# A change to a kernel

A Trainium2 kernel in Tile for eight cores. Each change is traced through the code before it is run; then its result is given, and at the end why.

## The inputs

From the reference program:

~~~python
D_MODEL = 2048
BATCH = 1
SEQ = 128
DEPTH = 1
DEC_BATCH = 1
DEC_SEQ = 512
PAST_LEN = 256
GRID_W = 64
N_HEADS_A = 8
HEAD_K = 128
HEAD_V = 128
WIDTH_A = N_HEADS_A * HEAD_V
N_GROUPS_B = 8
GROUP_C = 128
WIDTH_B = N_GROUPS_B * GROUP_C
MIX_WIDTH = WIDTH_A + WIDTH_B
SGU_CHUNK = 128
DELTA_CHUNK = 64
SHORT_CONV = 5
FFN_CONV = 3
D_FF = 5632
N_MOD = 6
EPS = 1e-6
QK_WIDTH = N_HEADS_A * HEAD_K
QKV_WIDTH = 2 * QK_WIDTH + WIDTH_A
IN_OFFSETS = (QKV_WIDTH, QKV_WIDTH + WIDTH_A, QKV_WIDTH + WIDTH_A + 2 * N_HEADS_A,
              QKV_WIDTH + WIDTH_A + 4 * N_HEADS_A, QKV_WIDTH + WIDTH_A + 4 * N_HEADS_A + WIDTH_B)
P_IN = QKV_WIDTH + WIDTH_A + 4 * N_HEADS_A + 2 * WIDTH_B
kernel_name = "hybrid_gdn_gmlp_flow_step"
_first_inputs = setup_float32
_narrow_inputs = setup_float32
~~~

The reference program's inputs, by name, type and shape, before any split over the cores:

~~~text
x_prompt: bfloat16 [1, 128, 2048]
x_sample: bfloat16 [1, 512, 2048]
state_fwd: bfloat16 [1, 1, 8, 128, 128]
state_bwd: bfloat16 [1, 1, 8, 128, 128]
c: bfloat16 [1, 2048]
c_ctx: bfloat16 [2048]
w_ada: bfloat16 [1, 2048, 12288]
b_ada: bfloat16 [1, 12288]
norm1_w: bfloat16 [1, 2048]
w_in: bfloat16 [1, 2048, 6176]
conv_a_w: bfloat16 [1, 1, 5, 3072]
a_log: bfloat16 [1, 2, 8]
dt_bias: bfloat16 [1, 2, 8]
gdn_norm_w: bfloat16 [1, 128]
sgu_norm_w: bfloat16 [1, 1024]
sgu_w: bfloat16 [1, 8, 128, 128]
sgu_b: bfloat16 [1, 8, 128]
w_out: bfloat16 [1, 2048, 2048]
norm2_w: bfloat16 [1, 2048]
w_up: bfloat16 [1, 2048, 11264]
ffn_conv_w: bfloat16 [1, 3, 3, 11264]
ffn_conv_b: bfloat16 [1, 11264]
w_down: bfloat16 [1, 5632, 2048]
final_norm_w: bfloat16 [2048]
~~~

## The kernel

This version passes the check below. Parts that the changes do not touch are left out, as marked.

~~~python
from collections import deque
import ml_dtypes
import numpy as np
import concourse.bass as bass
from concourse import mybir
F32 = mybir.dt.float32
BF = mybir.dt.bfloat16
A = mybir.AluOpType
AF = mybir.ActivationFunctionType
AX = mybir.AxisListType.X
SP = {mybir.EngineType.SP}
ALLC = ("core_a", "core_b", "hbm")
GROUPS = [list(range(8))]
D = 2048
KT = 16
EPS = 1e-6
FF = 704
LEVELS = (1, 2, 4, 8, 16, 32, 64)
FILL = (3, 3, 4, 4, 4, 4, 4)
def input_shard_spec():
    return {
        "c": (None, ALLC),
        "c_ctx": (ALLC,),
        "w_ada": (None, ALLC, None),
        "state_fwd": (None, None, ALLC, None, None),
        "state_bwd": (None, None, ALLC, None, None),
        "a_log": (None, None, ALLC),
        "dt_bias": (None, None, ALLC),
        "sgu_norm_w": (None, ALLC),
        "sgu_w": (None, ALLC, None, None),
        "sgu_b": (None, ALLC, None),
        "w_down": (None, ALLC, None),
        "norm2_w": (None, ALLC),
        "final_norm_w": (ALLC,),
    }
def _consts():
    n = np.arange(128)
    p, f = n[:, None], n[None, :]
    ident = (p == f).astype(np.float32)
    cum = np.stack([(p <= f), (p >= f)], 1).astype(np.float32)
    big = np.float32(1e30)
# ... lines 42 to 50 left out
    mk = []
    for m in LEVELS:
        full = (p // (2 * m) == f // (2 * m)) & ((p // m) % 2 == 0) & ((f // m) % 2 == 1)
        odd = full.reshape(128, 64 // m, 2, m)[:, :, 1].reshape(128, 64)
# ... lines 55 to 57 left out
    mk = np.stack(mk, 1).astype(np.float32)
    ca = np.concatenate([ident, np.ones((128, 128), np.float32)], 1)
    cb = np.concatenate([cum.reshape(128, -1), neg.reshape(128, -1), mk.reshape(128, -1)], 1)
    return ca.astype(ml_dtypes.bfloat16), cb.astype(ml_dtypes.bfloat16)
def kernel(tc, ins, outs):
    nc = tc.nc
    te, ve, se, po, sy = nc.tensor, nc.vector, nc.scalar, nc.gpsimd, nc.sync
    def exchange(out, src, stream=None, **pat):
        with tc.collective(replica_groups=GROUPS, shared_outs=[out], sems=1, stream=stream) as cc:
            (recv,) = cc.sems
            inc = cc.remote_dma_broadcast_einops(out, src, remote_sem=recv, **pat)
            cc.wait_inc(recv, inc, acquire=[out])
    def gather(out, src, pattern="R p f -> S p R f", stream=None):
        exchange(out, src, stream, repeat=pattern)
    def alltoall(out, src, pattern="R p S f -> S p R f", stream=None):
        exchange(out, src, stream, rearrange=pattern)
    pid = nc.partition_id()
    ca_np, cb_np = _consts()
    ca_d = nc.inline_tensor(ca_np, name="csta")
# ... lines 77 to 83 left out
    def at(kb, shape, dt, name, bufs=1):
        return bg.tile(shape, dt, name=name, offset=int(kb * 1024), bufs=bufs)
    def bank(tag="f", dt=F32):
        return psp.tile([128, 512 if dt == F32 else 1024], dt, name="ps_" + tag, tag=tag)
    ca = per.tile([128, 256], BF, name="ca")
    sy.dma_start(out=ca[:], in_=ca_d[:, :])
    ident, ones = ca[:, 0:128], ca[:, 128:256]
    stA, stB, stC, stD = (per.tile([128, 128], BF, name="st" + n) for n in "ABCD")
    for st_ in (stB, stA, stD, stC):
        ve.memset(st_[:], 0.0)
    def rows(ap):
        return ap.rearrange("(a p) -> a p", p=128)
    se.dma_start(out=stB[0:2, :], in_=rows(ins["c_ctx"][:]))
    se.dma_start(out=stB[2:4, :], in_=rows(ins["c"][0, :]))
    se.dma_start(out=stA[0:96, :], in_=rows(ins["b_ada"][0, :]))
    se.dma_start(out=stA[96:112, :], in_=rows(ins["norm1_w"][0, :]))
    se.dma_start(out=stA[112:114, :], in_=rows(ins["norm2_w"][0, :]))
    se.dma_start(out=stA[114:116, :], in_=rows(ins["final_norm_w"][:]))
# ... lines 102 to 106 left out
    wab = per.tile([128, KT, 32], BF, name="wab")
    NCB = 256 + 512 + 7 * 128
    cb = per.tile([128, NCB], BF, name="cb")
# ... lines 110 to 112 left out
    adb = per.tile([128, 2, 2], BF, name="adb")
# ... lines 114 to 116 left out
    st0 = per.tile([128, 2, 128], BF, name="st0")
    sguw = per.tile([128, 128], BF, name="sguw")
    sgub = per.tile([1, 128], BF, name="sgub")
    snw = per.tile([128, 128], BF, name="snw")
    xo = per.tile([128, 5, 256], BF, name="xo")
    ada2 = [at(56 + 8 * q, [128, 2, 2048], BF, f"ada2_{q}") for q in range(4)]
    wo = at(100, [128, KT, 256], BF, "wo")
    def load_x(i):
        sy.dma_start(out=xt[i][:], in_=ins["x_prompt"][0] if i == 0 else ins["x_sample"][0, (i - 1) * 128 : i * 128, :])
    def load_w(dst, col):
        sy.dma_start(out=dst, in_=w_in[:, :, bass.ds(col + pid * 128, 128)])
    mhalf = per.tile([128, 1], F32, name="mhalf")
    po.memset(mhalf[:], -0.5)
    epst = per.tile([128, 1], F32, name="epst")
    po.memset(epst[:], EPS)
    def rsqrt(out, src):
        return po.tensor_tensor(out, src, mhalf[0 : out.shape[0], :].to_broadcast([out.shape[0], out.shape[-1]]), op=A.pow)
    def rsqrt_act(out, src, scale):
        return se.activation(out, src, AF.Abs_reciprocal_sqrt, scale=scale, bias=epst[0 : out.shape[0], :])
    with tc.manual_schedule(engines=SP):
        for i in range(4):
# ... lines 138 to 141 left out
    pB = bank("f", BF)
    te.transpose(pB[:, 0:128], stB[:], ident)
    csil = per.tile([128, 2, 2], BF, name="csil")
    se.activation(csil[:].rearrange("p k v -> p v k"), pB[:, 0:4].rearrange("p (v k) -> p v k", v=2), AF.Silu)
    pA = bank("f", BF)
    te.transpose(pA[:, 0:128], stA[:], ident)
    colA = per.tile([128, 128], F32, name="colA")
    mods = per.tile([128, 96, 2], F32, name="mods")
    def ada_mm(wtile, lo, n, pm):
        for t in range(n):
            for k in range(2):
                te.matmul(
                    pm[:, (lo + t) * 2 : (lo + t) * 2 + 2],
                    lhsT=wtile[:, k, t * 128 : (t + 1) * 128],
                    rhs=csil[:, k, :],
                    start=k == 0,
                    stop=k == 1,
                )
    def mod_sum(lo, n, rec):
        o = mods[:, lo : lo + n].rearrange("p t v -> p (t v)")
        ve.tensor_reduce(o, rec.rearrange("p r f -> p f r"), axis=AX, op=A.add)
        ve.tensor_tensor(
            mods[:, lo : lo + n],
            mods[:, lo : lo + n],
            colA[:, lo : lo + n].unsqueeze(2).to_broadcast([128, n, 2]),
            op=A.add,
        )
    ssx = per.tile([128, 6], F32, name="ssx")
    rsx = per.tile([128, 6], F32, name="rsx")
    hT = at(0, [128, KT, 640], BF, "hT")
    hflat = hT[:].rearrange("p k t -> p (k t)")
    def ss_act(i, a, b, c):
        se.activation(hflat[:, i * D + a : i * D + b], xt[i][:, a:b], AF.Square, accum_out=ssx[:, c : c + 1])
    def ss_dve(i, a, b, c):
        ve.scalar_tensor_tensor(
            hflat[:, i * D + a : i * D + b], xt[i][:, a:b], 1.0, xt[i][:, a:b], A.mult, A.mult, accum_out=ssx[:, c : c + 1]
        )
    def rstd_x(i):
        ve.tensor_scalar(rsx[:, i : i + 1], ssx[:, i : i + 1], 1.0 / D, EPS, A.mult, A.add)
        rsqrt(rsx[:, i : i + 1], rsx[:, i : i + 1])
    def scale_x(i):
        ve.tensor_scalar(xt[i][:], xt[i][:], rsx[:, i : i + 1], None, A.mult)
    first = per.tile([1, 1], BF, name="first")
    first_f = per.tile([1, 1], F32, name="first_f")
    a1 = per.tile([128, 16, 2], F32, name="a1")
# ... lines 187 to 189 left out
    with tc.manual_schedule(engines={mybir.EngineType.DVE, mybir.EngineType.Activation}):
        ve.tensor_copy(first[:], ca[0:1, bass.ds(pid, 1)])
        ss_act(0, 0, D, 0)
        ss_dve(1, 0, D, 1)
# ... lines 194 to 273 left out
    CH = (1, 4, 2, 3, 0)
    GR = ((0, 2), (2, 4), (4, 5))
# ... lines 276 to 279 left out
    ZT = []
# ... lines 281 to 291 left out
    XX = at(47.5, [128, 5, 2, 256], BF, "XX")
# ... lines 293 to 295 left out
    def small(name, dt=F32, shape=(128, 5, 2)):
        return per.tile(list(shape), dt, name=name)
    zm = per.tile([128, 7, 2, 128], BF, name="zm")
    wabs = per.tile([128, KT, 4], BF, name="wabs")
    abt = per.tile([128, 5, 4], F32, name="abt")
# ... lines 301 to 306 left out
    E = per.tile([128, 5, 4, 128], BF, name="E")
    colB = per.tile([128, 16], F32, name="colB")
    gnw = per.tile([128, 1], F32, name="gnw")
# ... lines 310 to 318 left out
    ja = per.tile([128, 128], BF, name="ja")
    jk = per.tile([128, 128], BF, name="jk")
    colC = per.tile([128, 110], F32, name="colC")
    i32 = per.tile([128, 32], BF, name="i32")
    m2 = per.tile([128, 128], F32, name="m2")
    mo = per.tile([128, 4, 2, 2], F32, name="mo")
    a2 = per.tile([128, 2, 2], F32, name="a2")
    sg = per.tile([128, 5, 128], BF, name="sg")
    gsv = at(149, [128, 5, 128], BF, "gsv")
    uT = at(150.25, [128, 640], BF, "uT")
    sst = per.tile([128, 5], F32, name="sst")
    rsv = per.tile([128, 5], F32, name="rsv")
    ssr = per.tile([128, 8, 5], F32, name="ssr")
    swT = per.tile([128, 128], BF, name="swT")
    obT = per.tile([128, 640], BF, name="obT")
    svn = at(152.75, [128, 5, 128], BF, "svn")
    idf = per.tile([128, 128], F32, name="idf")
    sso = per.tile([128, 5], F32, name="sso")
    rso = per.tile([128, 5], F32, name="rso")
    oaS = [per.tile([128, n], BF, name=f"oaS{n}") for n in (384, 256)]
    og = per.tile([128, 5, 128], BF, name="og")
    Sb = per.tile([128, 2, 4, 128], BF, name="Sb")
    sto = per.tile([128, 2, 128], BF, name="sto")
    xoT = at(42.25, [128, 2, 640], BF, "xoT")
    nth = [0]
    def scratch():
        nth[0] += 1
        return at(44 + nth[0] % 3, [128, 256], F32, f"th{nth[0]}")
    def silu2(dst, src, n):
        for a in range(0, n, 256):
            b = min(n, a + 256)
            th = scratch()
            se.activation(th[:, 0 : b - a], src[:, a:b], AF.Tanh, scale=0.5)
            ve.scalar_tensor_tensor(dst[:, a:b], th[:, 0 : b - a], 1.0, src[:, a:b], A.add, A.mult)
    fills = deque()
    def fill(n):
        while n > 0 and fills:
            fills.popleft()()
            n -= 1
    def fill_project(w, evac_s, evac_p):
        box = {}
        def sample(k):
            if k == 0:
                box["s"] = bank("f")
            for kk in (k, k + 1):
                te.matmul(
                    box["s"][:], lhsT=w[:, kk, :], rhs=hT[:, kk, 128:640], start=kk == 0, stop=kk == KT - 1
                )
            if k == KT - 2:
                evac_s(box["s"][:])
        def prompt(k):
            if k == 0:
                box["p"] = bank("f")
            for kk in range(k, k + 8):
                te.matmul(
                    box["p"][:, 0:128], lhsT=w[:, kk, :], rhs=hT[:, kk, 0:128], start=kk == 0, stop=kk == KT - 1
                )
            if k == KT - 8:
                evac_p(box["p"][:, 0:128])
        fills.extend([lambda k=k: sample(k) for k in range(0, KT, 2)])
        fills.extend([lambda k=k: prompt(k) for k in range(0, KT, 8)])
    def fill_tokmajor(w, evac):
        box = {}
        def piece(i, k):
# ... lines 383 to 392 left out
            if k == 8 and i == 0:
                evac(slice(0, 1), p[:, 0:128])
        fills.extend([lambda i=i, k=k: piece(i, k) for i in (1, 2, 3, 4, 0) for k in (0, 8)])
    def conv_in(j):
        fill_project(
            wq[:, j],
            lambda p: se.copy(xpad[:, j, 134:646], p),
            lambda p: ve.tensor_copy(xpad[:, j, 2:130], p),
        )
    def conv5(dst, i, j):
        off = 0 if i == 0 else 132 + (i - 1) * 128
        for s in range(5):
            te.matmul(
                dst, lhsT=xpad[:, j, off + s : off + s + 128], rhs=dconv[:, j * 5 + s, :], start=s == 0, stop=s == 4
            )
    def cols(ap, m, par):
        return ap.rearrange("p (b t m) -> p b t m", t=2, m=m)[:, :, par, :]
    def cols2(ap, m, par):
        return ap.rearrange("p d (b t m) -> p d b t m", t=2, m=m)[:, :, :, par, :]
    def compact(ap, m):
        return ap.rearrange("p d (b m) -> p d b m", m=m)
    def ATt(i, d):
        return E[:, i, 2 * d, :]
    def XT(i, d):
        return XX[:, CH.index(i), d, (1 - d) * 128 : (1 - d) * 128 + 128]
    ET = mybir.EngineType
    ordered = tc.manual_schedule(engines={ET.PE, ET.DVE, ET.Activation})
    ordered.__enter__()
    ve.tensor_copy(
        wabs[:], wab[:].rearrange("p k (q h) -> p k q h", h=8)[:, :, :, bass.ds(pid, 1)].rearrange("p k q h -> p k (q h)")
    )
    ve.tensor_copy(zm[:], zmask.unsqueeze(2).to_broadcast([128, 7, 2, 128]))
    conv_in(1)
    fill(99)
    pab = bank("g")
    for i in range(5):
# ... lines 429 to 436 left out
    pB2 = bank("g", BF)
    te.transpose(pB2[:, 0:128], stD[:], ident)
    ve.tensor_copy(abt[:].rearrange("p c q -> p (c q)"), pab[:, 0:20])
    ve.tensor_tensor(spt[:], abt[:, :, 0:2], adb[:, 1, :].unsqueeze(1).to_broadcast([128, 5, 2]), op=A.add)
    ve.tensor_scalar(srel[:], spt[:], 0.0, None, A.max)
    ve.scalar_tensor_tensor(sneg[:], srel[:], -2.0, spt[:], A.mult, A.add)
    se.activation(ealog[:], adb[:, 0, :], AF.Exp)
    se.activation(ebe[:], abt[:, :, 2:4], AF.Exp, scale=-1.0)
    se.activation(sneg[:], sneg[:], AF.Exp)
    ve.tensor_scalar(ebe[:], ebe[:], 1.0, None, A.add)
    ve.reciprocal(beta[:], ebe[:])
    se.activation(sneg[:], sneg[:], AF.Ln, bias=1.0)
    se.activation(lnb[:], ebe[:], AF.Ln)
    ve.tensor_copy(colB[:], pB2[:, 0:16])
    ve.tensor_tensor(spt[:], srel[:], sneg[:], op=A.add)
    ve.scalar_tensor_tensor(glog[:], spt[:], -1.0, ealog[:].unsqueeze(1).to_broadcast([128, 5, 2]), A.mult, A.mult)
    ve.tensor_copy(ghl[:, 0], glog[:])
    ve.tensor_tensor(ghl[:, 1], glog[:], ghl[:, 0], op=A.subtract)
    ve.tensor_tensor(
        dconv[:],
        ident.unsqueeze(1).to_broadcast([128, 15, 128]),
        colB[:, 0:15].unsqueeze(2).to_broadcast([128, 15, 128]),
        op=A.mult,
    )
    ve.tensor_scalar(gnw[:], colB[:, 15:16], 0.5, None, A.mult)
    conv_in(0)
    fill(99)
    pg = bank("g")
    for d in range(2):
        for h in range(2):
            te.matmul(pg[:, d * 5 : d * 5 + 5], lhsT=cum[:, d, :], rhs=ghl[:, h, :, d], start=h == 0, stop=h == 1)
    for h in range(2):
        te.matmul(pg[:, 10:20], lhsT=ones, rhs=ghl[:, h].rearrange("p c d -> p (c d)"), start=h == 0, stop=h == 1)
    ve.tensor_copy(gc[:].rearrange("p c d -> p d c"), pg[:, 0:10].rearrange("p (d c) -> p d c", d=2))
    ve.tensor_scalar(ngc[:], gc[:], -1.0, None, A.mult)
# ... lines 472 to 480 left out
    def conv_kq(c):
        i = CH[c]
        pc = bank("g")
        conv5(pc[:, 0:128], i, 0)
        conv5(pc[:, 128:256], i, 1)
        silu2(kq[:, i, :], pc, 256)
    def decays(c):
        i = CH[c]
        pE = bank("f")
        te.matmul(pE[:], lhsT=ident, rhs=negm, start=True, stop=False)
        for d in range(2):
            for h in range(2):
                te.matmul(
                    pE[:, d * 256 : d * 256 + 256],
                    lhsT=ghl[:, h, i, d : d + 1].to_broadcast([128, 128]),
                    rhs=cum[:, d, :].unsqueeze(1).to_broadcast([128, 2, 128]),
                    start=False,
                    stop=h == 1 and d == 1,
                )
        for d in range(2):
            se.activation(E[:, i, 2 * d, :], pE[:, d * 256 : d * 256 + 128], AF.Exp, bias=ngc[:, i, d : d + 1])
            se.activation(
                E[:, i, 2 * d + 1, :],
                pE[:, d * 256 + 128 : d * 256 + 256],
                AF.Exp,
                bias=lnb[:, i, d : d + 1],
                scale=-1.0,
            )
    def norm_a(g):
        lo, hi = GR[g]
        for c in range(lo, hi):
            i = CH[c]
            se.activation(ja[:], kq[:, i, 0:128], AF.Square, accum_out=ssq[:, c, 0:1])
            ve.scalar_tensor_tensor(
                jk[:], kq[:, i, 128:256], 1.0, kq[:, i, 128:256], A.mult, A.mult, accum_out=ssq[:, c, 1:2]
            )
        rg = rqk[:, lo:hi].rearrange("p c a -> p (c a)")
        ve.tensor_scalar(rg, ssq[:, lo:hi].rearrange("p c a -> p (c a)"), 4.0 * EPS, None, A.add)
        return rsqrt(rg, rg)
    def norm_b(g):
        for c in range(*GR[g]):
            i = CH[c]
            ve.tensor_scalar(kn[:, i, :], kq[:, i, 128:256], rqk[:, c, 1:2], None, A.mult)
            ve.tensor_scalar(qn[:, i, :], kq[:, i, 0:128], rqk[:, c, 0:1], 128.0**-0.5, A.mult, A.mult)
            pT = bank("g", BF)
            te.transpose(pT[:, 0:128], qn[:, i, :], ident)
            te.transpose(pT[:, 128:256], kn[:, i, :], ident)
            se.copy(kqT[:, i, :], pT[:, 0:256])
    def norm_c(g):
        for c in range(*GR[g]):
            i = CH[c]
            pG = bank("g")
            te.matmul(pG[:, 0:256], lhsT=kqT[:, i, 128:256], rhs=kqT[:, i, :], start=True, stop=True)
            Ei = E[:, i].rearrange("p (d f) t -> p d (f t)", f=2)
            ve.tensor_tensor(Ei, pG[:, 0:256].unsqueeze(1).to_broadcast([128, 2, 256]), Ei, op=A.mult)
    conv_in(2)
    def conv_v(cs):
        p = bank("f")
        for n, i in enumerate(cs):
            conv5(p[:, n * 128 : (n + 1) * 128], i, 2)
        silu2(vv[:, cs[0] : cs[-1] + 1].rearrange("p c e -> p (c e)"), p, 128 * len(cs))
    fills.extend([lambda: conv_v((1, 2)), lambda: conv_v((3, 4)), lambda: conv_v((0,))])
    box2 = {}
    def ada_piece(q, h):
        if q == 0 and h == 0:
            box2["pm"] = bank("f")
        for t in range(8 * h, 8 * h + 8):
            for k in range(2):
                o = (q * 16 + t) * 2
                te.matmul(
                    box2["pm"][:, o : o + 2],
                    lhsT=ada2[q][:, k, t * 128 : (t + 1) * 128],
                    rhs=csil[:, k, :],
                    start=k == 0,
                    stop=k == 1,
                )
        if q == 3 and h == 1:
            ve.tensor_copy(m2[:], box2["pm"][:, 0:128])
    fills.extend([lambda q=q, h=h: ada_piece(q, h) for q in range(4) for h in range(2)])
    conv_kq(0)
    conv_kq(1)
    norm_a(0)
    conv_kq(2)
    conv_kq(3)
    decays(0)
    norm_a(1)
    conv_kq(4)
    decays(1)
    norm_b(0)
    last_rqk = norm_a(2)
    fill(1)
    decays(2)
    norm_c(0)
    norm_b(1)
    fill(1)
    decays(3)
    norm_c(1)
    norm_b(2)
    fill(1)
    decays(4)
    fill(1)
    norm_c(2)
    kdec = at(136, [128, 5, 2, 128], BF, "kdec")
    qdec = at(138.5, [128, 5, 2, 128], BF, "qdec")
    qdT = at(141, [128, 5, 2, 128], BF, "qdT")
    nwT = at(143.5, [128, 5, 2, 128], BF, "nwT")
    with tc.issue_after(last_rqk.ins):
        for i in CH[:4]:
            for d in range(2):
                po.tensor_scalar(kbg[:, i, d, :], kn[:, i, :], beg[:, i, d : d + 1], 0.0, A.mult, A.add)
    def operands():
        for i in CH:
            for d in range(2):
                po.tensor_scalar(vb[:, i, d, :], vv[:, i, :], beta[:, i, d : d + 1], 0.0, A.mult, A.add)
                po.tensor_scalar(kdec[:, i, d, :], kn[:, i, :], kdx[:, i, d : d + 1], 0.0, A.mult, A.add)
        for i in CH[:4]:
            for d in range(2):
                po.tensor_scalar(qdec[:, i, d, :], qn[:, i, :], egc[:, i, d : d + 1], 0.0, A.mult, A.add)
    def modulation():
        box2["mr2"] = at(26, [128, 8, 128], F32, "mr2")
        gather(box2["mr2"][:], m2[:])
        wup = box2["wup"] = at(56, [128, KT, 1408], BF, "wup")
        wup_src = ins["w_up"][0].rearrange("(t p) n -> p t n", p=128)
        for h in range(2):
            base = h * 5632
            sy.dma_start(out=wup[:, :, h * 640 : h * 640 + 640], in_=wup_src[:, :, bass.ds(base + pid * FF, 640)])
            sy.dma_start(
                out=wup[:, :, 1280 + h * 64 : 1344 + h * 64], in_=wup_src[:, :, bass.ds(base + 640 + pid * FF, 64)]
            )
    def ffn_conv_cols():
        pC_ = bank("g", BF)
        te.transpose(pC_[:, 0:128], stC[:], ident)
        ve.tensor_copy(colC[:], pC_[:, 0:110])
        for q in range(4):
            ve.tensor_copy(i32[32 * q : 32 * q + 32, :], ident[32 * q : 32 * q + 32, 32 * q : 32 * q + 32])
    fills.append(modulation)
    fills.append(operands)
    fills.append(ffn_conv_cols)
    def evac_g(sl, p):
        n = (sl.stop - sl.start) * 128
        silu2(sg[:, sl].rearrange("p c e -> p (c e)"), p, n)
    def evac_sv(sl, p):
        se.activation(gsv[:, sl].rearrange("p c e -> p (c e)"), p, AF.Gelu_apprx_tanh)
        for i in range(sl.start, sl.stop):
            se.activation(ja[:], gsv[:, i, :], AF.Square, accum_out=sst[:, i : i + 1])
    fill_tokmajor(wt[:, 1], evac_g)
    fill_tokmajor(wt[:, 0], evac_sv)
    def after_sv():
        gather(ssr[:], sst[:], stream="s")
    fills.append(after_sv)
    fill_project(
        wu,
        lambda p: se.activation(uT[:, 128:640], p, AF.Gelu_apprx_tanh),
        lambda p: se.activation(uT[:, 0:128], p, AF.Gelu_apprx_tanh),
    )
    def merge_a(li, m, g):
        lo, hi = GR[g]
        nq = 2 * (hi - lo)
        z = ZT[g][li]
        p1 = bank("g")
        for c in range(lo, hi):
            for d in range(2):
                par = 1 - d
                q = 2 * (c - lo) + d
                te.matmul(
                    p1[:, q * 64 : q * 64 + 64],
                    lhsT=E[:, CH[c], 2 * d + 1, :],
                    rhs=cols(XX[:, c, d, par * 128 : par * 128 + 128], m, par),
                    start=True,
                    stop=True,
                )
        ve.tensor_tensor(
            cols2(z[:, :, m : m + 128], m, 0),
            compact(p1[:, 0 : nq * 64].rearrange("p (q t) -> p q t", t=64), m),
            compact(zm[:, li].rearrange("p c (d t) -> p (c d) t", d=2)[:, 0:nq], m),
            op=A.mult,
        )
        return p1
    def merge_b(li, m, g, p1):
        lo, hi = GR[g]
        nq = 2 * (hi - lo)
        z = ZT[g][li]
        last = m == 64
        for c in range(lo, hi):
            q = 2 * (c - lo)
            zf, zb = z[:, q, 0:128], z[:, q + 1, m : m + 128]
            Xf, Xb = XX[:, c, 0, 0:128], XX[:, c, 1, 128:256]
            o = q * 64
            te.matmul(p1[:, 256 + o : 320 + o], lhsT=Xf, rhs=cols(zf, m, 1), start=True, stop=True)
            te.matmul(p1[:, o + 64 : o + 128], lhsT=Xb, rhs=cols(zb, m, 0), start=True, stop=True)
            if not last:
                te.matmul(p1[:, 320 + o : 384 + o], lhsT=zb, rhs=cols(Xb, m, 1), start=True, stop=True)
                te.matmul(p1[:, o : o + 64], lhsT=zf, rhs=cols(Xf, m, 0), start=True, stop=True)
        pv_ = p1[:].rearrange("p (s c d t) -> p s c d t", s=2, d=2, t=64)
        if last:
            for s, d in ((1, 0), (0, 1)):
                xv = XX[:, lo:hi, d, s * 192 : s * 192 + 64]
                ve.tensor_tensor(xv, xv, pv_[:, s, 0 : hi - lo, d, :], op=A.add)
            return
        XS = XX[:, lo:hi].rearrange("p c d (s f) -> p (c d) s f", s=2)
        for s in range(2):
            xv = cols2(XS[:, :, s, :], m, s)
            ve.tensor_tensor(
                xv,
                xv,
                compact(p1[:, s * 256 : s * 256 + nq * 64].rearrange("p (q t) -> p q t", t=64), m),
                op=A.add,
            )
    for li, m in enumerate(LEVELS):
        p1s = [merge_a(li, m, g) for g in range(3)]
        fill(2)
        for g in range(3):
            merge_b(li, m, g, p1s[g])
        fill(FILL[li])
        if li == 4:
            for i in CH[:4]:
                pQ = bank("g", BF)
                for d in range(2):
                    te.transpose(pQ[:, d * 128 : d * 128 + 128], qdec[:, i, d, :], ident)
                se.copy(qdT[:, i].rearrange("p d t -> p (d t)"), pQ[:, 0:256])
    for i in CH[:4]:
        pw = bank("g")
        for d in range(2):
            te.matmul(pw[:, d * 128 : d * 128 + 128], lhsT=kbg[:, i, d, :], rhs=XT(i, d), start=True, stop=True)
        se.mul(nwT[:, i].rearrange("p d t -> p (d t)"), pw[:, 0:256], -1.0)
    vn = at(52.5, [128, 5, 2, 128], BF, "vn")
    Sf = at(55, [128, 2, 128], F32, "Sf")
    fill(1)
    for s in range(4):
        pvs = []
        for d in range(2):
            i = 1 + s if d == 0 else 4 - s
            sb = st0[:, d, :] if s == 0 else Sb[:, d, s, :]
            pv = bank("g")
            pvs.append(pv)
            te.matmul(pv[:, 0:128], lhsT=XT(i, d), rhs=vb[:, i, d, :], start=True, stop=False)
            te.matmul(pv[:, 0:128], lhsT=nwT[:, i, d, :], rhs=sb, start=False, stop=True)
            if d == 0:
                ve.tensor_copy(vn[:, i, d, :], pv[:, 0:128])
            else:
                se.copy(vn[:, i, d, :], pv[:, 0:128])
        fill(1)
        if s < 3:
            for d in range(2):
                i = 1 + s if d == 0 else 4 - s
                te.matmul(pvs[d][:, 128:256], lhsT=kdec[:, i, d, :], rhs=vn[:, i, d, :], start=True, stop=True)
            for f32 in range(2):
                for d in range(2):
                    i = 1 + s if d == 0 else 4 - s
                    sf = st0[:, d, :] if s == 0 else Sf[:, d, :]
                    o = Sf[:, d, :] if f32 else Sb[:, d, s + 1, :]
                    ve.scalar_tensor_tensor(o, sf, egl[:, i, d : d + 1], pvs[d][:, 128:256], A.mult, A.add)
            fill(1)
        else:
            pvs = []
            for d in range(2):
                pv = bank("g")
                pvs.append(pv)
                te.matmul(pv[:, 0:128], lhsT=XT(0, d), rhs=vb[:, 0, d, :], start=True, stop=True)
                ve.tensor_copy(vn[:, 0, d, :], pv[:, 0:128])
    oaG = [at(10, [128, 8, 384], BF, "oaG0"), at(16, [128, 8, 256], BF, "oaG1")]
    def out_a(chunks, lo):
        po_ = bank("g")
        hi = lo + len(chunks)
        for c, i in enumerate(chunks):
            o = po_[:, c * 128 : (c + 1) * 128]
            n = 0
            for d in range(2):
                s = i - 1 if d == 0 else 4 - i
                if i > 0:
                    sb = st0[:, d, :] if s == 0 else Sb[:, d, s, :]
                    te.matmul(o, lhsT=qdT[:, i, d, :], rhs=sb, start=n == 0, stop=False)
                    n += 1
                te.matmul(o, lhsT=ATt(i, d), rhs=vn[:, i, d, :], start=n == 0, stop=d == 1)
                n += 1
            se.activation(ja[:], o, AF.Square, accum_out=sso[:, lo + c : lo + c + 1])
        rsqrt_act(rso[:, lo:hi], sso[:, lo:hi], 1.0 / 128)
        for c, i in enumerate(chunks):
            ve.scalar_tensor_tensor(
                og[:, lo + c, :], po_[:, c * 128 : (c + 1) * 128], rso[:, lo + c : lo + c + 1], sg[:, i, :], A.mult, A.mult
            )
    def out_b(chunks, lo, dst):
        pto = bank("g", BF)
        for c, i in enumerate(chunks):
            te.transpose(pto[:, c * 128 : (c + 1) * 128], og[:, lo + c, :], ident)
        ve.tensor_scalar(dst, pto[:, 0 : len(chunks) * 128], gnw[:], None, A.mult)
    def sgu_a():
        ve.tensor_reduce(rsv[:], ssr[:].rearrange("p r f -> p f r"), axis=AX, op=A.add)
        ve.tensor_scalar(rsv[:], rsv[:], 1.0 / 1024, EPS, A.mult, A.add)
        rsqrt(rsv[:], rsv[:])
        pw_ = bank("f", BF)
        te.transpose(pw_[:, 0:128], sguw[:], ident)
        ve.tensor_copy(swT[:], pw_[:, 0:128])
    def sgu_b():
        pmx, pmp = bank("f"), bank("f")
        for i in range(5):
            ve.scalar_tensor_tensor(svn[:, i, :], gsv[:, i, :], rsv[:, i : i + 1], snw[:], A.mult, A.mult)
            o = pmp[:, 0:128] if i == 0 else pmx[:, (i - 1) * 128 : i * 128]
            te.matmul(o, lhsT=svn[:, i, :], rhs=swT[:], start=True, stop=False)
            te.matmul(o, lhsT=ones[0:1, :], rhs=sgub[:], start=False, stop=True)
        ve.tensor_tensor(obT[:, 128:640], pmx[:], uT[:, 128:640], op=A.mult)
        ve.tensor_tensor(obT[:, 0:128], pmp[:, 0:128], uT[:, 0:128], op=A.mult)
    fill(99)
    rsqrt_act(first_f[:], epst[0:1, :], 1.0)
    sgu_a()
    out_a((0, 1, 2), 0)
    sgu_b()
    obg = at(0, [128, 8, 640], BF, "obg")
    gather(obg[:], obT[:])
    out_b((0, 1, 2), 0, oaS[0][:])
    gather(oaG[0][:], oaS[0][:], stream="a")
    out_a((3, 4), 3)
    for t in range(2):
        px = bank("f", BF)
        for i in range(5):
            te.transpose(px[:, i * 128 : (i + 1) * 128], xo[:, i, t * 128 : (t + 1) * 128], ident)
        ve.tensor_copy(xoT[:, t, :], px[:, 0:640])
    out_b((3, 4), 3, oaS[1][:])
    gather(oaG[1][:], oaS[1][:], stream="b")
    pvs = []
    for d in range(2):
        pv = bank("g")
        te.matmul(pv[:, 128:256], lhsT=kdec[:, 0, d, :], rhs=vn[:, 0, d, :], start=True, stop=True)
        se.copy(sto[:, d, :], pv[:, 128:256])
    ve.tensor_copy(idf[:], ident)
    mod_sum(32, 64, box2["mr2"][:])
    wup = box2["wup"]
    ve.tensor_copy(mo[:], mods[:, 32:96].rearrange("p (m t) v -> p m t v", m=4)[:, :, bass.ds(pid * 2, 2), :])
    ve.scalar_tensor_tensor(
        a2[:], mo[:, 2], 1.0, colA[:, 112:114].unsqueeze(2).to_broadcast([128, 2, 2]), A.add, A.mult
    )
    xres = at(32, [128, 2, 640], F32, "xres")
    x1 = at(37, [128, 2, 640], F32, "x1")
    SETS = (
        (384, ((0, 128, 0, 0), (128, 256, 128, 1))),
        (256, ((384, 256, 0, 1),)),
    )
    xm = [per.tile([128, 2, 386], BF, name="xmA"), per.tile([128, 2, 256], BF, name="xmB")]
    ve.tensor_copy(xm[0][:, :, 384:386], mo[:, 1])
    h2 = [at(108, [128, 8, 2, 386], BF, "h2A"), at(120.5, [128, 8, 2, 256], BF, "h2B")]
    rsB = [at(52.5, [128, 384], F32, "rsA"), at(54, [128, 256], F32, "rsBB")]
    sqs = [at(146.5, [128, 2, 384], BF, "sq0"), at(148, [128, 2, 256], BF, "sq1")]
    def wout(si, half, t, src):
        N, segs = SETS[si]
        pb = bank("f")
        for r in range(8):
            te.matmul(
                pb[:, 0:N], lhsT=wo[:, 8 * half + r, t * 128 : (t + 1) * 128], rhs=src(r), start=r == 0, stop=r == 7
            )
        for c0, n, o, v in segs:
            ve.scalar_tensor_tensor(
                (x1 if half == 0 else xres)[:, t, c0 : c0 + n],
                pb[:, o : o + n],
                mo[:, 0, t, v : v + 1],
                (xres if half == 0 else xoT)[:, t, c0 : c0 + n],
                A.mult,
                A.add,
            )
    def ob_part(si):
        c0, c1 = (0, 384) if si == 0 else (384, 640)
        for t in range(2):
            wout(si, 1, t, lambda r: obg[:, r, c0:c1])
    def oa_part(si):
        N, segs = SETS[si]
        for t in range(2):
            wout(si, 0, t, lambda r: oaG[si][:, r, :])
            for c0, n, o, v in segs:
                ve.tensor_scalar(xm[si][:, t, o : o + n], x1[:, t, c0 : c0 + n], a2[:, t, v : v + 1], None, A.mult)
                se.activation(sqs[si][:, t, o : o + n], x1[:, t, c0 : c0 + n], AF.Square)
        gather(h2[si][:].rearrange("p r t f -> p r (t f)"), xm[si][:].rearrange("p t f -> p (t f)"), stream=("a", "b")[si])
    def rstd_gather(si):
        nt = SETS[si][0] // 128
        pss = bank("g")
        for c in range(nt):
            for t in range(2):
                te.matmul(
                    pss[:, c : c + 1],
                    lhsT=sqs[si][:, t, c * 128 : (c + 1) * 128],
                    rhs=ones[:, 0:1],
                    start=t == 0,
                    stop=t == 1,
                )
        ssl = per.tile([128, nt], F32, name=f"ssl{si}")
        se.copy(ssl[:], pss[:, 0:nt])
        ssg = per.tile([128, 8, nt], F32, name=f"ssg{si}")
        gather(ssg[:], ssl[:], stream=("s", None)[si])
        return ssg
    def rstd_bcast(si, ssg):
        nt = SETS[si][0] // 128
        rsl = per.tile([128, nt], F32, name=f"rsl{si}")
        ve.tensor_reduce(rsl[:], ssg[:].rearrange("p r f -> p f r"), axis=AX, op=A.add)
        rsqrt_act(rsl[:], rsl[:], 1.0 / D)
        pbc = bank("g")
        for c in range(nt):
            te.matmul(
                pbc[:, c * 128 : (c + 1) * 128],
                lhsT=rsl[:, c : c + 1].to_broadcast([128, 128]),
                rhs=idf[:],
                start=True,
                stop=True,
            )
        ve.tensor_copy(rsB[si][:], pbc[:, 0 : nt * 128])
    ob_part(0)
    oa_part(0)
    ssgs = [rstd_gather(0)]
    ob_part(1)
    oa_part(1)
    ssgs.append(rstd_gather(1))
    ordered.__exit__(None, None, None)
    dgp = at(24, [128, 11, 9, 32], BF, "dgp")
    for ct in range(11):
        if ct < 10:
            w_ = colC[:, 0:90].rearrange("p (h t c) -> p h t c", h=2, c=5)[:, ct // 5, :, ct % 5]
        else:
            w_ = colC[:, 90:99]
        po.tensor_tensor(
            dgp[:, ct],
            i32[:].unsqueeze(1).to_broadcast([128, 9, 32]),
            w_.unsqueeze(2).to_broadcast([128, 9, 32]),
            op=A.mult,
        )
    def bcol(blocks, name):
        b = per.tile([128, 4], F32, name=name)
        for i in range(4):
            for cg, ct in blocks[i]:
                po.tensor_copy(
                    b[32 * cg : 32 * cg + 32, i : i + 1], colC[32 * i : 32 * i + 32, 99 + ct : 100 + ct]
                )
        return b
    TAIL = (
# ... lines 911 to 915 left out
    GATE = tuple(tuple((j, j) for j in range(4)) for _ in range(4))
    VAL = tuple(tuple((j, 5 + j) for j in range(4)) for _ in range(4))
# ... lines 918 to 924 left out
    for i in range(4):
        for j in range(4):
            sy.dma_start(
                out=wdn[32 * j : 32 * j + 32, i, :], in_=wd[128 * j + 32 * i : 128 * j + 32 * i + 32, :]
            )
    for n, b in enumerate((0, 1, 2, 4)):
        sy.dma_start(out=wdn[32 * n : 32 * n + 32, 4, :], in_=wd[512 + 32 * b : 544 + 32 * b, :])
    for n, b in enumerate((3, 5)):
        sy.dma_start(out=wdn[32 * n : 32 * n + 32, 5, :], in_=wd[512 + 32 * b : 544 + 32 * b, :])
    PADW = 660 + 130
# ... lines 935 to 939 left out
    biasC = per.tile([128, 11, 2], F32, name="biasC")
    def pgrid(ct):
        return pads[:, ct, 0:660].rearrange("p (r f) -> p r f", r=10)
    ORDER = (4, 9, 10, 0, 1, 2, 3, 5, 6, 7, 8)
    def up(si, ct):
        N = SETS[si][0]
        M = 386 if si == 0 else 256
        ps_ = bank("f" if ct % 2 else "g")
        for k in range(KT):
            te.matmul(
# ... lines 950 to 969 left out
    def bg_ts(si):
        cnt[0] += 1
        return at(100 + 1.5 * (cnt[0] % 4), [128, 384], F32, f"ts{cnt[0]}")
    actT = at(45, [128, 6, 640], BF, "actT")
    def conv(blocks, si):
# ... lines 975 to 977 left out
        for tap in range(9):
            dy, dx = tap // 3, tap % 3
            for i, cg, ct in order:
                r = slice(32 * i, 32 * i + 32)
                te.matmul(
# ... lines 983 to 987 left out
                    tile_position=(32 * i, 32 * cg),
                    skip_group_check=True,
                )
        if si == 0:
            for tap in range(3):
                for i, cg, ct in order:
                    r = slice(32 * i, 32 * i + 32)
                    te.matmul(
# ... lines 996 to 1000 left out
                        tile_position=(32 * i, 32 * cg),
                        skip_group_check=True,
                    )
        return pcs
    NA = 320
    def conv_tail(si):
# ... lines 1007 to 1010 left out
        for i in range(4):
            src = pcs[i][:, 0:NA]
            if i < 2:
                se.activation(gtl[64:96, i, :], src[0:32], AF.Silu, bias=bT[0:32, i : i + 1])
                se.activation(gt5[i][96:128, :], src[32:64], AF.Silu, bias=bT[32:64, i : i + 1])
            else:
                se.activation(gt5[i - 2][64:96, :], src[0:32], AF.Silu, bias=bT[0:32, i : i + 1])
        for i in range(4):
            src = pcs[i][:, 0:NA]
            if i < 2:
                ve.scalar_tensor_tensor(
                    actT[32 * i : 32 * i + 32, 4, c], src[64:96], bT[64:96, i : i + 1], gtl[64:96, i, :], A.add, A.mult
                )
            else:
                o = actT[64:128, 4, c] if i == 2 else actT[0:64, 5, c]
                ve.scalar_tensor_tensor(
                    o, src[64:128], bT[64:128, i : i + 1], gt5[i - 2][64:128, :], A.add, A.mult
                )
    gts = [at(108 + 2.5 * si, [128, 4, NA], BF, f"gts{si}") for si in range(2)]
    def conv_gate(si):
        pcs = conv(GATE, si)
        for i in range(4):
            se.activation(gts[si][:, i, :], pcs[i][:, 0:NA], AF.Silu, bias=bG[:, i : i + 1])
    def conv_val(si):
        pcs = conv(VAL, si)
        for i in range(4):
            ve.scalar_tensor_tensor(
                actT[:, i, si * NA : si * NA + NA], pcs[i][:, 0:NA], bV[:, i : i + 1], gts[si][:, i, :], A.add, A.mult
            )
    KORD = (4, 5, 0, 1, 2, 3)
    DOWN = (
# ... lines 1042 to 1045 left out
    def down(g, tags="fg"):
        c0, N, _ = DOWN[g]
        part = at((56, 66, 72)[g], [128, 16, N], BF, f"part{g}")
        for t in range(16):
            ps_ = bank(tags[t % 2])
            for n, k in enumerate(KORD):
                kk = 64 if k == 5 else 128
                te.matmul(
                    ps_[:, 0:N],
                    lhsT=wdn[0:kk, k, t * 128 : (t + 1) * 128],
                    rhs=actT[0:kk, k, c0 : c0 + N],
                    start=n == 0,
                    stop=n == 5,
                )
            if t % 2:
                se.copy(part[:, t, :], ps_[:, 0:N])
            else:
                ve.tensor_copy(part[:, t, :], ps_[:, 0:N])
        rec = at((76, 86, 92)[g], [128, 8, 2 * N], BF, f"rec{g}")
        alltoall(rec[:], part[:].rearrange("p (s t) f -> p s (t f)", s=8))
        return rec
    def finish_tokens(g, rec):
        c0, N, tiles = DOWN[g]
# ... lines 1069 to 1103 left out
        rsy = per.tile([128, nt], F32, name=f"rsy{g}")
# ... lines 1105 to 1139 left out
~~~

## The check

Each version is built for the chip and then run in the instruction-level simulator with its race detector on. The run must end, and the outputs must be finite and agree with the reference within bounds. A version can fail by a data race, a semaphore race, a deadlock, NaN or inf, wrong values, a read of memory that it has not written, or a refusal by the build. The simulator fills memory that was never written with NaN and refuses most reads of bytes that still belong to an earlier tile. Tile gives a tile its slot at its first write; tiles of one tag take their slots in the order in which the code first writes them, while other ready work may be reordered; a deadlock over slots is found when the kernel is built.

## Change 1, to the kernel above

~~~diff
--- before.py
+++ after.py
@@ -16,7 +16,6 @@
 EPS = 1e-6
 FF = 704
 LEVELS = (1, 2, 4, 8, 16, 32, 64)
-FILL = (3, 3, 4, 4, 4, 4, 4)
 def input_shard_spec():
     return {
         "c": (None, ALLC),
@@ -560,25 +559,24 @@
     conv_kq(0)
     conv_kq(1)
     norm_a(0)
+    decays(0)
     conv_kq(2)
     conv_kq(3)
-    decays(0)
     norm_a(1)
+    decays(1)
     conv_kq(4)
-    decays(1)
+    decays(2)
     norm_b(0)
     last_rqk = norm_a(2)
-    fill(1)
-    decays(2)
+    fill(2)
+    decays(3)
     norm_c(0)
     norm_b(1)
-    fill(1)
-    decays(3)
+    fill(2)
+    decays(4)
     norm_c(1)
     norm_b(2)
-    fill(1)
-    decays(4)
-    fill(1)
+    fill(2)
     norm_c(2)
     kdec = at(136, [128, 5, 2, 128], BF, "kdec")
     qdec = at(138.5, [128, 5, 2, 128], BF, "qdec")
@@ -686,18 +684,43 @@
                 compact(p1[:, s * 256 : s * 256 + nq * 64].rearrange("p (q t) -> p q t", t=64), m),
                 op=A.add,
             )
-    for li, m in enumerate(LEVELS):
-        p1s = [merge_a(li, m, g) for g in range(3)]
-        fill(2)
-        for g in range(3):
-            merge_b(li, m, g, p1s[g])
-        fill(FILL[li])
-        if li == 4:
+    slots = [(li, m, g) for li, m in enumerate(LEVELS) for g in range(3)]
+    prev = None
+    for n, slot in enumerate(slots):
+        p1 = merge_a(*slot)
+        if prev:
+            merge_b(*prev)
+        prev = (*slot, p1)
+        fill(1 + n % 2)
+        if n == 13:
             for i in CH[:4]:
                 pQ = bank("g", BF)
                 for d in range(2):
                     te.transpose(pQ[:, d * 128 : d * 128 + 128], qdec[:, i, d, :], ident)
                 se.copy(qdT[:, i].rearrange("p d t -> p (d t)"), pQ[:, 0:256])
+        if n == 17:
+            mod_sum(32, 64, box2["mr2"][:])
+            ve.tensor_copy(mo[:], mods[:, 32:96].rearrange("p (m t) v -> p m t v", m=4)[:, :, bass.ds(pid * 2, 2), :])
+            ve.scalar_tensor_tensor(
+                a2[:], mo[:, 2], 1.0, colA[:, 112:114].unsqueeze(2).to_broadcast([128, 2, 2]), A.add, A.mult
+            )
+    merge_b(*prev)
+    def sgu_a():
+        ve.tensor_reduce(rsv[:], ssr[:].rearrange("p r f -> p f r"), axis=AX, op=A.add)
+        ve.tensor_scalar(rsv[:], rsv[:], 1.0 / 1024, EPS, A.mult, A.add)
+        rsqrt(rsv[:], rsv[:])
+        pw_ = bank("f", BF)
+        te.transpose(pw_[:, 0:128], sguw[:], ident)
+        ve.tensor_copy(swT[:], pw_[:, 0:128])
+    def sgu_b():
+        pmx, pmp = bank("f"), bank("f")
+        for i in range(5):
+            ve.scalar_tensor_tensor(svn[:, i, :], gsv[:, i, :], rsv[:, i : i + 1], snw[:], A.mult, A.mult)
+            o = pmp[:, 0:128] if i == 0 else pmx[:, (i - 1) * 128 : i * 128]
+            te.matmul(o, lhsT=svn[:, i, :], rhs=swT[:], start=True, stop=False)
+            te.matmul(o, lhsT=ones[0:1, :], rhs=sgub[:], start=False, stop=True)
+        ve.tensor_tensor(obT[:, 128:640], pmx[:], uT[:, 128:640], op=A.mult)
+        ve.tensor_tensor(obT[:, 0:128], pmp[:, 0:128], uT[:, 0:128], op=A.mult)
     for i in CH[:4]:
         pw = bank("g")
         for d in range(2):
@@ -731,6 +754,8 @@
                     o = Sf[:, d, :] if f32 else Sb[:, d, s + 1, :]
                     ve.scalar_tensor_tensor(o, sf, egl[:, i, d : d + 1], pvs[d][:, 128:256], A.mult, A.add)
             fill(1)
+            if s == 1:
+                sgu_a()
         else:
             pvs = []
             for d in range(2):
@@ -764,25 +789,8 @@
         for c, i in enumerate(chunks):
             te.transpose(pto[:, c * 128 : (c + 1) * 128], og[:, lo + c, :], ident)
         ve.tensor_scalar(dst, pto[:, 0 : len(chunks) * 128], gnw[:], None, A.mult)
-    def sgu_a():
-        ve.tensor_reduce(rsv[:], ssr[:].rearrange("p r f -> p f r"), axis=AX, op=A.add)
-        ve.tensor_scalar(rsv[:], rsv[:], 1.0 / 1024, EPS, A.mult, A.add)
-        rsqrt(rsv[:], rsv[:])
-        pw_ = bank("f", BF)
-        te.transpose(pw_[:, 0:128], sguw[:], ident)
-        ve.tensor_copy(swT[:], pw_[:, 0:128])
-    def sgu_b():
-        pmx, pmp = bank("f"), bank("f")
-        for i in range(5):
-            ve.scalar_tensor_tensor(svn[:, i, :], gsv[:, i, :], rsv[:, i : i + 1], snw[:], A.mult, A.mult)
-            o = pmp[:, 0:128] if i == 0 else pmx[:, (i - 1) * 128 : i * 128]
-            te.matmul(o, lhsT=svn[:, i, :], rhs=swT[:], start=True, stop=False)
-            te.matmul(o, lhsT=ones[0:1, :], rhs=sgub[:], start=False, stop=True)
-        ve.tensor_tensor(obT[:, 128:640], pmx[:], uT[:, 128:640], op=A.mult)
-        ve.tensor_tensor(obT[:, 0:128], pmp[:, 0:128], uT[:, 0:128], op=A.mult)
     fill(99)
     rsqrt_act(first_f[:], epst[0:1, :], 1.0)
-    sgu_a()
     out_a((0, 1, 2), 0)
     sgu_b()
     obg = at(0, [128, 8, 640], BF, "obg")
@@ -803,13 +811,7 @@
         te.matmul(pv[:, 128:256], lhsT=kdec[:, 0, d, :], rhs=vn[:, 0, d, :], start=True, stop=True)
         se.copy(sto[:, d, :], pv[:, 128:256])
     ve.tensor_copy(idf[:], ident)
-    mod_sum(32, 64, box2["mr2"][:])
     wup = box2["wup"]
-    ve.tensor_copy(mo[:], mods[:, 32:96].rearrange("p (m t) v -> p m t v", m=4)[:, :, bass.ds(pid * 2, 2), :])
-    ve.scalar_tensor_tensor(
-        a2[:], mo[:, 2], 1.0, colA[:, 112:114].unsqueeze(2).to_broadcast([128, 2, 2]), A.add, A.mult
-    )
-    xres = at(32, [128, 2, 640], F32, "xres")
     x1 = at(37, [128, 2, 640], F32, "x1")
     SETS = (
         (384, ((0, 128, 0, 0), (128, 256, 128, 1))),
@@ -820,34 +822,47 @@
     h2 = [at(108, [128, 8, 2, 386], BF, "h2A"), at(120.5, [128, 8, 2, 256], BF, "h2B")]
     rsB = [at(52.5, [128, 384], F32, "rsA"), at(54, [128, 256], F32, "rsBB")]
     sqs = [at(146.5, [128, 2, 384], BF, "sq0"), at(148, [128, 2, 256], BF, "sq1")]
-    def wout(si, half, t, src):
-        N, segs = SETS[si]
-        pb = bank("f")
-        for r in range(8):
-            te.matmul(
-                pb[:, 0:N], lhsT=wo[:, 8 * half + r, t * 128 : (t + 1) * 128], rhs=src(r), start=r == 0, stop=r == 7
-            )
-        for c0, n, o, v in segs:
-            ve.scalar_tensor_tensor(
-                (x1 if half == 0 else xres)[:, t, c0 : c0 + n],
-                pb[:, o : o + n],
-                mo[:, 0, t, v : v + 1],
-                (xres if half == 0 else xoT)[:, t, c0 : c0 + n],
-                A.mult,
-                A.add,
-            )
+    wbanks = {}
     def ob_part(si):
         c0, c1 = (0, 384) if si == 0 else (384, 640)
         for t in range(2):
-            wout(si, 1, t, lambda r: obg[:, r, c0:c1])
+            pb = wbanks[si, t] = bank("f")
+            for r in range(8):
+                te.matmul(
+                    pb[:, 0 : c1 - c0],
+                    lhsT=wo[:, 8 + r, t * 128 : (t + 1) * 128],
+                    rhs=obg[:, r, c0:c1],
+                    start=r == 0,
+                    stop=False,
+                )
     def oa_part(si):
         N, segs = SETS[si]
         for t in range(2):
-            wout(si, 0, t, lambda r: oaG[si][:, r, :])
+            pb = wbanks[si, t]
+            for r in range(8):
+                te.matmul(
+                    pb[:, 0:N],
+                    lhsT=wo[:, r, t * 128 : (t + 1) * 128],
+                    rhs=oaG[si][:, r, :],
+                    start=False,
+                    stop=r == 7,
+                )
             for c0, n, o, v in segs:
-                ve.tensor_scalar(xm[si][:, t, o : o + n], x1[:, t, c0 : c0 + n], a2[:, t, v : v + 1], None, A.mult)
-                se.activation(sqs[si][:, t, o : o + n], x1[:, t, c0 : c0 + n], AF.Square)
+                ve.scalar_tensor_tensor(
+                    x1[:, t, c0 : c0 + n],
+                    pb[:, o : o + n],
+                    mo[:, 0, t, v : v + 1],
+                    xoT[:, t, c0 : c0 + n],
+                    A.mult,
+                    A.add,
+                )
+                if t == 0:
+                    se.mul(xm[si][:, t, o : o + n], x1[:, t, c0 : c0 + n], a2[:, t, v : v + 1])
+                else:
+                    ve.tensor_scalar(xm[si][:, t, o : o + n], x1[:, t, c0 : c0 + n], a2[:, t, v : v + 1], None, A.mult)
         gather(h2[si][:].rearrange("p r t f -> p r (t f)"), xm[si][:].rearrange("p t f -> p (t f)"), stream=("a", "b")[si])
+        c0, c1 = (0, 384) if si == 0 else (384, 640)
+        se.activation(sqs[si][:], x1[:, :, c0:c1], AF.Square)
     def rstd_gather(si):
         nt = SETS[si][0] // 128
         pss = bank("g")
@@ -881,9 +896,9 @@
             )
         ve.tensor_copy(rsB[si][:], pbc[:, 0 : nt * 128])
     ob_part(0)
+    ob_part(1)
     oa_part(0)
     ssgs = [rstd_gather(0)]
-    ob_part(1)
     oa_part(1)
     ssgs.append(rstd_gather(1))
     ordered.__exit__(None, None, None)
~~~

### Trace

1. The hunks, in order.
 - (a) `FILL` is deleted.
 - (b) Each `decays(c)` moves earlier, and the four `fill(1)` become three `fill(2)`. This touches `E`, tag "f" banks and the `fills` queue.
 - (c) The level loop becomes 21 slots. `merge_a` of slot n comes before `merge_b` of slot n-1, with `fill(1 + n % 2)`. The `qdT` transposes are at n == 13, and `mod_sum`, `mo`, `a2` are at n == 17. `sgu_a` and `sgu_b` are defined earlier.
 - (d) `sgu_a()` is called inside the state loop at `s == 1`. It reads `ssr` and `sguw`, writes `rsv` and `swT`, and takes one "f" bank.
 - (e) The later `sgu_a` call, the old `mod_sum` block and `xres` are removed.
 - (f) `wout` is replaced by accumulation of both halves in `wbanks`, four "f" banks. `x1` is formed once, `xm` for t == 0 comes from `se.mul`, and `sqs` is one activation after the gather.
 - (g) `ob_part(1)` goes before `oa_part(0)`.

2. Hunk (a): is `FILL` still read? Its only printed use, `fill(FILL[li])`, is deleted in (c). Closed.

3. Hunk (b): does an early `decays` lose an input? It reads `ident`, `negm`, `ghl`, `cum`, `ngc` and `lnb`. The printed writers of `ghl`, `ngc` and `lnb` all come before `conv_kq(0)`. It writes `E[:, i]`, and `norm_c(g)` multiplies `E` for the chunks of GR[g]. `norm_c(0)` needs decays 0 and 1, `norm_c(1)` needs 2 and 3, and `norm_c(2)` needs 4. In the new order decays(3) precedes `norm_c(0)` and decays(4) precedes `norm_c(1)`. Closed.

4. The queue itself, since (b) and (c) alter when its items are emitted. After the `fill(99)` for `conv_in(0)`, `conv_in(2)` extends the queue through `fill_project`. No printed `fill(99)` drains it there. The contents in order are:
 - items 1-10: `conv_in(2)`. `range(0, KT, 2)` gives 8 and `range(0, KT, 8)` gives 2.
 - items 11-13: `conv_v`.
 - items 14-21: `ada_piece`, 4 × 2.
 - items 22, 23, 24: `modulation`, `operands`, `ffn_conv_cols`.
 - items 25-34: `fill_tokmajor(wt[:, 1], evac_g)`, 5 × 2.
 - items 35-44: `fill_tokmajor(wt[:, 0], evac_sv)`.
 - item 45: `after_sv`, that is `gather(ssr[:], sst[:], stream="s")`.
 - items 46-55: `fill_project(wu, ...)`.
 Lines 472 to 480 are left out, but they stand before `conv_in(2)`, after the `fill(99)` for `conv_in(0)`. The extends of both fill helpers are printed, so these counts do not rest on hidden lines.

5. Pops in the old code, as a check of the count. Four before the loop, then per level 2 + FILL: 5, 5, 6, 6, 6, 6, 6 = 40, giving 44. The `fill(1)` before the state loop pops number 45, exactly `after_sv`. The old `sgu_a` came after `fill(99)`. The count is consistent with the passing code.

6. Pops in the new code. Three `fill(2)` make 6. In the loop the cumulative pops are 1 after n=0, 3 after n=1, 4 after n=2, 16 after n=10, 18 after n=11, 21 after n=13, 27 after n=17 and 31 after n=20. The total after the loop is 37.

7. Is `qdec` written before the transposes at n == 13? `operands` is item 23. After n=11, 6 + 18 = 24 items are out. Closed. `vb` and `kdec` come from the same item, before the state loop.

8. Is `box2["mr2"]` present at n == 17? `modulation` is item 22, popped at n=10 (6 + 16 = 22). The key exists and the gather is emitted, so `mod_sum` depends on a written tile. `colA` and `mods` are allocated earlier. `idf` and `wup` stay behind and are not needed there. Closed.

9. Does interleaving break the merge? `merge_a(1, 2, 0)` is slot 3 and reads group 0 of `XX`. `merge_b` of slot 0 is emitted in slot 1, before it. The final `merge_b(*prev)` handles slot 20, ahead of the `nwT` matmuls. Two "g" banks for `p1` are live at a time, where the old code held three. Closed.

10. Is `ssr` written when `sgu_a` reads it? The code after the loop:
 - `fill(1)` before `for s in range(4)`: 38.
 - s=0: `fill(1)` after the `vn` copies gives 39, and `fill(1)` at the end of the branch gives 40.
 - s=1: 41, then 42, then `if s == 1: sgu_a()`.
 Items 43 and 44, the last `evac_sv` group (chunk 0), are not emitted. Item 45, the gather into `ssr`, is not emitted either.

11. What happens then? The first line of `sgu_a` is `ve.tensor_reduce(rsv[:], ssr[:]...)`. `ssr` is a `per.tile` named once, and its only printed writer is `after_sv`. Continuing: s=2 reaches 44, and the `fill(1)` of s=3 pops number 45. The gather is therefore emitted two state steps after the read. Can the scheduler move it ahead? Dependencies follow the order in which the code emits accesses, so the gather into `ssr` would come after the read as a write-after-read. No earlier write exists to wait for. A tile gets its slot at its first write, and here the first access is a read.

12. Could another writer of `ssr` sit in an unseen line? `ssr` is allocated at `ssr = per.tile([128, 8, 5], F32, name="ssr")`. Between there and `sgu_a` the left-out code is lines 383 to 392 (`piece`), 429 to 436 and 472 to 480. All of it precedes the completion of `sst`, except the pieces, whose job is the projection. Even a complete gather could not have been made, since `sst[:, 0:1]` comes with item 44. The finding stands.

13. Remaining places: `sgu_b` still comes after `fill(99)`, so `uT` and `gsv` are complete there, though `rsv` derives from the bad read. `rsqrt` on gpsimd uses SBUF tiles only, which is legal.

14. Hunk (f): `wbanks` accumulates 16 matmuls per bank, `start=r == 0` in `ob_part` and `stop=r == 7` in `oa_part`. The four groups are four tiles, each padded to a bank, so no group's first matmul clears another's bits; the Trainium skill's PSUM page makes the clear per bank and quadrant. The sum `mo*(oa+ob)+xoT` equals the old two-step form. `se.mul` with a [128,1] SBUF operand fits ScalarE's per-partition scale. The `sqs[si]` shape [128, 2, N] matches `x1[:, :, c0:c1]`.

15. Do four live "f" banks fit? Nothing between `ob_part(0)` and `oa_part(1)` takes another "f" bank, since `rstd_gather` uses "g". The pool's `bufs` is in a left-out line, so a slot deadlock cannot be settled here. `xres` has no remaining reader. Open only on the bank count.

16. Weighing. The read of `ssr` before its only write is fixed by emission order and holds on every schedule. The "f" bank count is merely possible. If the read were somehow allowed, the bytes would be NaN or another tile's, and `rsv` would spread them into `obT`. The forecast is a read of memory never written, at `tensor_reduce` in `sgu_a`.

Verdict before the run: it reads memory that it has not written, or goes out of bounds (chance of passing: 5 in 100).

### Result

The version read memory that it had not written, or went out of bounds.

~~~text
concourse.bass_interp.WorkerFailure: Worker process crashed during simulation: 1 (exit code 1), 2 (exit code 1), 3 (exit code 1), 4 (exit code 1), 5 (exit code 1), 6 (exit code 1), 7 (exit code 1), 8 (exit code 1)
Worker 1 raised RuntimeError: Attempt to read data for sbuf tensor ssr_515 (id: 94) accessed memory that's uninitialized
(The other workers' errors are in this exception's `raised`, and on stderr.)
~~~

## Trying a fix

Steps 10 and 11 found it: `ssr_515` in worker 1's message is the `ssr` that `sgu_a` reduces after 42 pops, while its gather is item 45. Queuing the `evac_sv` group and `after_sv` before `evac_g` makes it item 35, and `sgu_a` keeps its early place.

~~~diff
--- before.py
+++ after.py
@@ -622,9 +622,9 @@
         for i in range(sl.start, sl.stop):
             se.activation(ja[:], gsv[:, i, :], AF.Square, accum_out=sst[:, i : i + 1])
-    fill_tokmajor(wt[:, 1], evac_g)
     fill_tokmajor(wt[:, 0], evac_sv)
     def after_sv():
         gather(ssr[:], sst[:], stream="s")
     fills.append(after_sv)
+    fill_tokmajor(wt[:, 1], evac_g)
     fill_project(
         wu,
~~~

Items 25 to 34 complete `sst`, and item 35 emits the gather at n=19, before the state loop. `sg` is then complete at item 45, still ahead of `out_a`. The queue length and the other items keep their numbers. `sgu_a` takes its "f" bank while a token-major group is likely open. The main risk is a hidden second fault: the four live "f" banks of `wbanks` rest on a left-out pool size. That leaves passing more likely than not. Chance of passing: 80 in 100.

The patched version passed the check.

The run confirms the order: with the gather as item 35, emitted at n=19, `sgu_a` at `s == 1` passes; the patched version was not run on a chip. The patch cures the fault and changes only the order in which the groups are queued. It gives up the early place of the `evac_g` group, whose last piece now comes out in s=3. Raising the `fill(1)` before `for s in range(4)` to `fill(4)` is another place, untested. The bank doubt fell away, though no run tested hunk (f) alone.

## Why change 1 failed

Tile derives dependencies from the emission order, and of the accesses of the `acquire=` buffer the count announced by `cc.wait_inc` holds only later ones, so a read emitted first has no write to wait for. The unchanged kernel was protected by calling `sgu_a` after `fill(99)`.

On a chip the values would be wrong too: by the code, `rsv` would come from leftover bytes and scale `svn` and `obT` (not run).

The trace in hindsight. Step 10 decided it, with steps 4 and 6 supplying the counts. Recounted, 6 + 31 = 37, then 38, 40 and 42 hold, and so does step 5's old total of 45.

The open doubt of step 15, four live "f" banks in `wbanks`, is settled for the build and the simulator: the patched version keeps those lines unchanged and passes. Steps 12 and 15 touched left-out lines; step 12's exclusion of an earlier `ssr` writer agrees with the message, and so does step 11's view of emission order.

To carry over. When a reader of a tile is moved earlier while its writer sits in a queue of deferred work, count the pops up to the reader and compare with the writer's place in the queue, including every change in the fill counts.
